# A change to a kernel

A Trainium2 kernel in raw Bass. Each change is traced through the code before it is run; then its result is given, and at the end why.

## The inputs

From the reference program:

~~~python
D_MODEL = 1024
BATCH = 1
SEQ = 512
DEPTH = 1
MLA_HEADS = 8
MLA_NOPE = 64
MLA_ROPE = 32
MLA_V = 64
MLA_Q_LORA = 512
MLA_KV_LORA = 256
DIL_HEADS = 8
DIL_HEAD_DIM = 64
DIL_PATTERNS = ((128, 1), (512, 4), (2048, 16))
DIL_WIDTH = DIL_HEADS * DIL_HEAD_DIM
MIX_WIDTH = MLA_HEADS * MLA_V + DIL_WIDTH
IN_COLS = MLA_Q_LORA + MLA_KV_LORA + MLA_ROPE + 3 * DIL_WIDTH
SPLITS = (MLA_Q_LORA,
          MLA_Q_LORA + MLA_KV_LORA,
          MLA_Q_LORA + MLA_KV_LORA + MLA_ROPE,
          MLA_Q_LORA + MLA_KV_LORA + MLA_ROPE + DIL_WIDTH,
          MLA_Q_LORA + MLA_KV_LORA + MLA_ROPE + 2 * DIL_WIDTH)
D_FF = 2816
CONV_WIDTH = 3
ROPE_THETA = 10000.0
EPS = 1e-6
Q_BLOCK = 128
NEG_INF = -1e30
DEPTH_2 = 2
MIX_WIDTH_2 = D_MODEL
DA_WIDTH = MIX_WIDTH_2 // 2
SC_WIDTH = MIX_WIDTH_2 // 4
LRU_WIDTH = MIX_WIDTH_2 - DA_WIDTH - SC_WIDTH
DA_HEAD_DIM = 64
DA_HEADS = DA_WIDTH // (2 * DA_HEAD_DIM)
NUM_BUCKETS = 32
MAX_DISTANCE = 128
SUBLN_EPS = 1e-5
SC_KERNEL = 3
def setup_inputs(seed=0):
    out = dict(first_inputs(seed))
    for name, value in second_inputs(seed + 1).items():
        if name != "x":
            out[name + "_2"] = value
    return out
def setup_inputs(seed=0):
    import zlib
    import numpy as np
    out = dict(_drawn_inputs(seed))
    spreads = {}
    factors = {'g_mix_norm': 5.883,
     'g_q_lat': 8.0,
     'g_kv_lat': 3.434,
     'g_mla_q_nope': 8.0,
     'g_mla_q_pe': 8.0,
     'g_mla_k_nope': 8.0,
     'g_mla_k_pe': 8.0,
     'g_dil_q': 8.0,
     'g_dil_k': 8.0,
     'b_conv': 4.054,
     'ffn1_norm_2': 4.244,
     'lam_k1_2': 5.199,
     'lam_k2_2': 8.0,
     'subln_gain_2': 20.081,
     'lru_conv_b_2': 113.392,
     'lru_ba_2': 200.0,
     'lru_bx_2': 200.0,
     'ffn2_norm_2': 6.284,
     'final_norm_2': 20.871,
     'lru_wa_2': 28.008,
     'lru_lambda_2': 25.312,
     'lru_conv_w_2': 8.0,
     'lru_wx_2': 8.0}
    for name, (base, spread) in spreads.items():
        noise = np.random.default_rng([zlib.crc32(name.encode()), seed]).standard_normal(out[name].shape)
        drawn = base * np.exp(spread * noise) if base else spread * noise
        out[name] = __import__('jax').numpy.asarray(drawn.astype(out[name].dtype))
    for name, factor in factors.items():
        out[name] = (out[name] * factor).astype(out[name].dtype)
    return out
~~~

## The kernel

This version passes the check below. Parts that the changes do not touch are left out, as marked.

~~~python
from contextlib import ExitStack
import math
import numpy as np
import concourse.bass as bass
from concourse import mybir
from concourse.alu_op_type import AluOpType as ALU
ACT = mybir.ActivationFunctionType
F32 = mybir.dt.float32
F32R = mybir.dt.float32r
I32 = mybir.dt.int32
P = 128
S = 512
D = 1024
DT = D // P
# ... lines 15 to 17 left out
UB = 16
LAYERS = 2
# ... lines 20 to 22 left out
ADA_EARLY = 8
U_ADA = 24
# ... lines 25 to 28 left out
def ffn_units(f):
# ... lines 30 to 32 left out
    return names + [("down" + f, 3 * c + part) for c in range(4) for part in range(3)]
# ... lines 34 to 41 left out
UNITS = split_units()
UNIT = {name: n for n, name in enumerate(UNITS)}
N_QB, N_KVB, N_WO = UNIT["qb", 0], UNIT["kvb", 0], UNIT["wo", 0]
# ... lines 45 to 51 stand in the diff
        out.append(name)
        out += [("ada", a) for a in ADA_AFTER.get(name, ())]
    return out
STREAM = stream_order()
AT = {name: v for v, name in enumerate(STREAM)}
U_PAD = 0
def stored_order():
    out = [("ada", a) for a in range(ADA_EARLY, U_ADA)]
# ... lines 60 to 69 left out
    at, n = {}, 0
# ... lines 71 to 73 left out
        at[name] = n
# ... lines 75 to 77 left out
    at, n = {}, 0
# ... lines 79 to 81 left out
        at[name] = n
        n += w
    return at, n
COL, NCOL = column_plan()
LCOL, NLCOL = layer_plan()
CONST = {name: n * P for n, name in enumerate(("ident", "ones", "perm64", "permq"))}
QAT = {3: (0, 0, 0), 2: (1, 0, 512), 0: (1, 384, 896), 1: (2, 0, 1024)}
# ... lines 89 to 100 left out
LOG_EXP = "natural_log_exp_and_others"
SUB_EPS = 1e-5
class Signals:
# ... lines 104 to 106 left out
    def inc(self, kind, *step, by=1):
        if kind not in self.sems:
            self.sems[kind] = self.ctx.enter_context(self.nc.semaphore("s_" + kind))
        self.count[kind] = self.count.get(kind, 0) + by
        if self.built:
            assert self.value[step] == (kind, self.count[kind]), (kind, step)
        else:
            assert step not in self.value, step
            self.value[step] = (kind, self.count[kind])
        return self.sems[kind], by
    def land(self, kind, *step):
        return self.inc(kind, *step, by=16)
    def at(self, *step):
        if not self.built:
            return None, 0
        kind, v = self.value[step]
        return self.sems[kind], v
# ... lines 124 to 128 left out
def build(nc, wstream, ada_in, x_in, pos_in, cols_in, layer_in, const_in, strip_in, bucket_in, rel_in, lru_in, y_out):
    scratch = nc.dram_tensor("bias_by_distance", (8, 640), F32, kind="Internal").ap()
    strips_dram = nc.dram_tensor("bias_strips", (8, P, S), F32, kind="Internal").ap()
    with ExitStack() as ctx:
        sig = Signals(nc, ctx)
        inc, land, at = sig.inc, sig.land, sig.at
# ... lines 135 to 141 left out
        raw = [place(f"raw{s}", [P, UB, P]) for s in range(2)]
# ... lines 143 to 145 left out
        ahi = place("ahi", [P, DT, S], F32R)
        alo = place("alo", [P, DT, S], F32R)
# ... lines 148 to 150 left out
        def region(name, tile, shape, dt=F32):
            return place(name, shape, dt, big + int(tile * TILE))
        const = place("const", [P, len(CONST) * P])
        cols = place("cols", [P, NCOL])
        lc = [place(f"lc{l}", [P, NLCOL]) for l in range(LAYERS)]
        bd = [place(f"bd{l}", [P, 4, P]) for l in range(LAYERS)]
        mod = place("mod", [P, 48])
        gcol = place("gcol", [P, 16])
        small = place("small", [P, 16])
# ... lines 160 to 163 left out
        lsmall = [place(f"lsmall{l}", [P, 32]) for l in range(LAYERS)]
        sq = [place(f"sq{s}", [P, S]) for s in range(2)]
        tmp = [place(f"tmp{s}", [P, S]) for s in range(4)]
        rstd = place("rstd", [P, S])
# ... lines 168 to 173 stand in the diff
        qn, qp, kn = region("qn", 17, [P, 4, S]), region("qp", 21, [P, 2, S]), region("kn", 4, [P, 4, S])
        qt, kt_ = region("qt", 9, [P, 8, S]), region("kt", 17, [P, 8, S])
        mla_out = [(region(f"mla_hi{i}", 9 + 2 * i, [P, S], F32R), region(f"mla_lo{i}", 10 + 2 * i, [P, S], F32R)) for i in range(4)]
        vt, zv = region("vt", 25, [P, 4, S]), region("zv", 17, [P, 4, S])
        sin_dil, cos_dq, cos_dk = (region(name, 29 + n, [P, S]) for n, name in enumerate(("sin_dil", "cos_dq", "cos_dk")))
        strip_row = region("strip_row", 32, [P, S])
        kv_hi, kv_lo = region("kv_hi", 33, [P, 2, S], F32R), region("kv_lo", 35, [P, 2, S], F32R)
        angles = [region("angle_dil", 34, [P, S]), region("angle_mla", 35, [P, S])]
        pos_i, rel = region("pos_i", 36, [1, S], I32), region("rel", 33, [32, 8])
        sin_mla, cos_q, cos_k = (region(name, 37 + n, [P, S]) for n, name in enumerate(("sin_mla", "cos_q", "cos_k")))
        onehot, dist = region("onehot", 38, [32, 2 * 640]), region("dist", 25, [8, 640])
        E = [region(f"E{s}", 33 + 2.5 * s, [P, PACKED]) for s in range(2)]
# ... lines 186 to 213 left out
        vtok2 = region("vtok2", 34.5, [P, 4, P])
        strip2 = [[region(f"strip{h}{m}", 35.5 + 2 * h + m, [P, S]) for m in range(2)] for h in range(2)]
        otok = tmp[0]
        W = [region(f"W{n}", 39.5 + n, [P, S]) for n in range(4)] + [tmp[3]]
        def C(name, w=P):
            return const[:, CONST[name]:CONST[name] + w]
        def col(name, j=0):
            return cols[:, COL[name] + j:COL[name] + j + 1]
        def lcol(l, name, j=0):
            return lc[l][:, LCOL[name] + j:LCOL[name] + j + 1]
        def bank(b, m=P, n=S, lo=0):
            return ps[lo:lo + m, b, 0:n]
# ... lines 226 to 231 stand in the diff
            if f == "c":
                return col("ffn1_0", j)
            return lcol(int(f[1]), "mix" if f[0] == "1" else "next", j)
# ... lines 235 to 267 left out
        def pe_program(pe):
            def mm3(out, s, b, m, rhi, rlo, start, stop, home=None):
                wh, wl = (w[:, b, 0:m] for w in home or (whi[s], wlo[s]))
                pe.matmul(out, wh, rhi, start=start, stop=False)
                pe.matmul(out, wl, rhi, start=False, stop=False)
                return pe.matmul(out, wh, rlo, start=False, stop=stop)
            def unit(u, banks, inputs, parts, order=range(DT), width=P):
                pe.wait_ge(*at("lo", u))
                for kt in order:
                    if inputs:
                        pe.wait_ge(*at(*inputs(kt)))
                    for m in range(2):
                        hi, lo = parts(kt)
                        ins = mm3(bank(banks[m]), u % 2, kt * 2 + m, P, hi, lo, kt == order[0], kt == order[-1], (hi_of(u), lo_of(u)))
                ins.then_inc(*inc("unit", "unit", u))
            def a_parts(kt):
                return ahi[:, kt, :], alo[:, kt, :]
            def total(b, key):
                pe.matmul(bank(b), C("ones"), rstd[:], start=True, stop=True).then_inc(*inc("total", "total", key))
            def total_last(key, last):
                pe.wait_ge(*at("added", key, DT - 2))
                pe.wait_ge(*at(last, 3))
# ... lines 290 to 302 stand in the diff
                for m in range(2):
                    for e in range(2):
                        ins = pe.matmul(ps[:, b, lo + m:lo + m + 1], part[:, e, P * m:P * (m + 1)], C("ones")[:, 0:1],
# ... lines 306 to 332 stand in the diff
                    ins = pe.matmul(ps[0:17, 3, :], sel[:, SEL_LQ:SEL_LQ + 17], sq[j % 2][:], start=(j == 0), stop=False)
# ... lines 334 to 345 stand in the diff
            unit(2, (0, 1), None, a_parts)
            for j in range(2, 4):
                lat_sum("q", j)
            def kv_weights(kt, e, at_, m):
                return tuple(by_heads(w[N_KVB % 2])[:, kt, e, at_:at_ + m] for w in (whi, wlo))
            def product(t):
                b = projected_bank(t)
                if t == "pe":
                    u, m = UNIT["z", 18], 96
                    blocks = [(whi[u % 2][:, 2 * kt, 0:m], wlo[u % 2][:, 2 * kt, 0:m], ahi[:, kt, :], alo[:, kt, :]) for kt in range(DT)]
# ... lines 356 to 379 left out
                ins.then_inc(*(inc("unit", "unit", u) if t in UNIT_ENDS else inc("tile_mm", "tile_mm", t)))
# ... lines 381 to 399 left out
            def turn(t):
                tile, rows, by, _, _ = source(t)
# ... lines 402 to 430 left out
            def head_scores(h, *free):
# ... lines 432 to 443 left out
                for i in Q_ORDER:
                    b, off, _ = QAT[i]
# ... lines 446 to 500 left out
                    ins.then_inc(*(inc("unit", "unit", u) if m else inc("tile_mm", "z_mm", j)))
# ... lines 502 to 580 left out
                    ins.then_inc(*(inc("unit", "unit", u) if c % 4 == 3 else inc("tile_mm", "wo_part", c)))
# ... lines 582 to 589 left out
                    ins.then_inc(*(inc("unit", "unit", u) if c % 4 == 3 else inc("tile_mm", "wo_rest", c)))
# ... lines 591 to 652 left out
                                ins.then_inc(*(inc("unit", "unit", u) if m else inc("tile_mm", "end_mm")))
# ... lines 654 to 752 left out
                    ins.then_inc(*(inc("unit", "unit", u) if c % 4 == 3 else inc("tile_mm", "out_part", l, c)))
# ... lines 754 to 765 left out
                        ins.then_inc(*(inc("unit", "unit", u) if c % 4 == 3 else inc("tile_mm", "out_rest", l, c)))
# ... lines 767 to 842 left out
        def act_program(act):
            def split(u):
                act.wait_ge(*at("raw", AT[UNITS[u]]))
                if u == N_UP:
                    act.wait_ge(*at("mix", HEADS - 1))
                elif u >= 2:
# ... lines 849 to 861 stand in the diff
                for m in range(2 if gain else 0):
                    j = j0 + m
                    act.wait_ge(*at(name, j))
                    if gain:
                        if j == 0 and banks_done:
                            act.wait_ge(*at(*banks_done))
                        act.activation(ahi[:, j, :], x[:, j, :], ACT.Copy, scale=gain(j)).then_inc(*inc("a_hi", "a_hi", sum_key, j))
                for m in range(2):
# ... lines 870 to 872 left out
                    act.activation(sq[m][:], x[:, j, :], ACT.Square).then_inc(*inc("x_sq", "x_sq", sum_key, j))
            def modulated(key, g, sh):
                for j in range(DT):
                    act.wait_ge(*at("scaled", key, j))
                    act.activation(ahi[:, j, :], tmp[j % 4][:], ACT.Identity, bias=mod[:, sh + j:sh + j + 1])\
                        .then_inc(*inc("a_hi", "a_hi", key, j))
            act.dma_start(cols[:], cols_in).then_inc(*land("d_cols", "cols"))
# ... lines 880 to 912 stand in the diff
                act.activation(a[:, 8:10], lc[l][:, LCOL["lambda"]:LCOL["lambda"] + 2], ACT.Abs).then_inc(*inc("decay_act", "decay_abs", l))
                act.wait_ge(*at("decay_abs", l))
# ... lines 915 to 930 stand in the diff
                act.activation(hi[:, j, :], bank(b), ACT.Copy, scale=col(gain, j)).then_inc(*inc("lat_hi", "lat_hi", kind, j))
                if j >= 2 or kind == "kv":
                    act.wait_ge(*at("lat_sum", "q", j - 2 if kind == "q" else j + 2))
                act.activation(sq[j % 2][:], bank(b), ACT.Square).then_inc(*inc("lat_sq", "lat_sq", kind, j))
# ... lines 935 to 937 left out
            for n, (cos, sin) in enumerate(((cos_dq, sin_dil), (cos_q, sin_mla))):
                act.wait_ge(*at("angle_ok", n))
                act.activation(sin[:], angles[n][:], ACT.Sin)
                act.activation(tmp[n][:], angles[n][:], ACT.Abs).then_inc(*inc("angle_abs", "angle_abs", n))
                act.wait_ge(*at("angle_abs", n))
                act.activation(cos[:], tmp[n][:], ACT.Sin, bias=HALF_PI, scale=-1.0).then_inc(*inc("table", "table", n))
# ... lines 944 to 946 left out
            def split_queries(g):
                u = N_QB + g
                act.wait_ge(*at("raw", AT["qb", g]))
                act.wait_ge(*at("unit", u - 2))
                for n, (a, b, lo, w) in enumerate(QUERY_PARTS):
                    act.activation(by_tile(whi[u % 2])[:, :, a:b].rearrange("p k (h d) -> p k h d", h=4),
                                   of_queries(raw[AT["qb", g] % 2], lo, w), ACT.Copy).then_inc(*inc("hi", *(("hi", u) if n else ("hi_q", u))))
# ... lines 954 to 957 left out
            def squares(t, rows, b):
# ... lines 959 to 963 left out
                act.activation(sq[n % 2][0:rows, :], bank(b, rows), ACT.Square).then_inc(*inc("tile", "tile", t))
            def projected(t):
                b = projected_bank(t)
                act.wait_ge(*(at("unit", UNIT_ENDS[t]) if t in UNIT_ENDS else at("tile_mm", t)))
                if t[0] == "v":
                    act.activation(vt[:, t[1], :], bank(b), ACT.Copy).then_inc(*inc("tile", "tile", t))
                else:
                    tile, rows, _, _, _ = source(t)
                    act.activation(tile, bank(b, rows), ACT.Copy)
                    squares(t, rows, b)
            def z_out(j, b):
                u = UNIT["z", 6 + j - j % 2]
                act.wait_ge(*(at("unit", u) if j % 2 else at("z_mm", j)))
# ... lines 977 to 979 left out
                else:
                    act.activation(zv[:, j - 8, :], bank(b), ACT.Copy).then_inc(*inc("tile", "tile", ("z", j)))
            def head_seed(kind, b, n, out, bias):
                act.wait_ge(*at("stat", {"q": ("qp", 1), "kv": ("kn", 3), "z": ("z", 7)}[kind]))
                act.activation(out[0:n, :], ps[0:n, b, :], ACT.Ln, bias=bias).then_inc(*inc("head_seed", "head_log", kind))
                act.wait_ge(*at("head_log", kind))
                act.activation(out[0:n, :], out[0:n, :], ACT.Exp, scale=-0.5).then_inc(*inc("head_seed", "head_seed", kind))
            def split_kv():
                act.wait_ge(*at("raw", AT["kvb", 0]))
                act.wait_ge(*at("unit", N_KVB - 2))
                for kt in range(2):
                    for e in range(2):
                        act.activation(by_heads(whi[N_KVB % 2])[:, kt, e, :].rearrange("p (h d) -> p h d", h=8),
                                       of_heads(raw[AT["kvb", 0] % 2])[:, kt, :, e, :], ACT.Copy).then_inc(*inc("hi", *(("hi", N_KVB) if kt and e else ("hi_kv", kt, e))))
# ... lines 994 to 1251 left out
            root(6, "end")
        def dve_program(dve):
            def split(u):
                dve.wait_ge(*at("hi", u))
                r = AT[UNITS[u]] % 2
                dve.tensor_tensor(lo_of(u)[:], raw[r][:], hi_of(u)[:].bitcast(F32), ALU.subtract).then_inc(*inc("lo_dve", "lo", u))
# ... lines 1258 to 1264 stand in the diff
                dve.tensor_tensor(sq[1][:], rstd[:], rstd[:], ALU.mult).then_inc(*inc("rstd", "seed_2", key))
                dve.wait_ge(*at("seed_2", key))
                dve.scalar_tensor_tensor(sq[1][:], bank(6), -0.5 / D, sq[1][:], ALU.mult, ALU.mult).then_inc(*inc("rstd", "seed_m", key))
                dve.wait_ge(*at("seed_m", key))
                dve.scalar_tensor_tensor(rstd[:], sq[1][:], 1.5, rstd[:], ALU.add, ALU.mult).then_inc(*inc("rstd", "rstd", key))
            def clear(key):
                dve.memset(rstd[:], D * 1e-6 / P).then_inc(*inc("clear", "clear", key))
            def add_square(key, j):
                dve.wait_ge(*at("x_sq", key, j))
                dve.wait_ge(*(at("added", key, j - 1) if j else at("clear", key)))
                dve.tensor_tensor(rstd[:], rstd[:], sq[j % 2][:], ALU.add).then_inc(*inc("added", "added", key, j))
            def residual(step, name, scale, gain, sum_key, j0):
                dve.wait_ge(*at(*step))
                if sum_key == "end" and j0 == DT - 2:
                    j = DT - 2
                    dve.scalar_tensor_tensor(x[:, j, :], bank(2), scale(j), x[:, j, :], ALU.mult, ALU.add).then_inc(*inc("x", name, j))
                    add_square("end", j)
                    dve.wait_ge(*at("unit", len(UNITS) - 1))
# ... lines 1283 to 1288 left out
                if gain:
                    for m in range(2):
                        j = j0 + m
                        dve.wait_ge(*at("a_hi", sum_key, j))
# ... lines 1293 to 1296 left out
            def modulated(key, root_key, n_gain, g, sh):
                dve.wait_ge(*at("rstd", root_key))
                dve.wait_ge(*at("gain", n_gain))
                for j in range(DT + 1):
                    if j < DT:
                        if j >= 4:
                            dve.wait_ge(*at("a", key, j - 4))
                        dve.scalar_tensor_tensor(tmp[j % 4][:], x[:, j, :], gcol[:, g + j:g + j + 1], rstd[:], ALU.mult, ALU.mult)\
                            .then_inc(*inc("scaled", "scaled", key, j))
                    if j > 0:
                        n = j - 1
                        dve.wait_ge(*at("a_hi", key, n))
                        dve.scalar_tensor_tensor(alo[:, n, :], tmp[n % 4][:], mod[:, sh + n:sh + n + 1], ahi[:, n, :].bitcast(F32),
                                                 ALU.add, ALU.subtract).then_inc(*inc("a", "a", key, n))
            def scaled_gain(n, g, c):
                dve.tensor_scalar(gcol[:, 8 * n:8 * n + 8], mod[:, c:c + 8], 1.0, None, ALU.add).then_inc(*inc("gain", "gain_1", n))
                dve.wait_ge(*at("gain_1", n))
                dve.tensor_tensor(gcol[:, 8 * n:8 * n + 8], gcol[:, 8 * n:8 * n + 8], cols[:, COL[g]:COL[g] + 8], ALU.mult)\
                    .then_inc(*inc("gain", "gain", n))
# ... lines 1316 to 1328 stand in the diff
                    else:
                        dve.wait_ge(*at("ada_part", a, kt - 2))
                        dve.scalar_tensor_tensor(y, w, c, y, ALU.mult, ALU.add).then_inc(*inc("ada_part", "ada_part", a, kt))
            def ada_out(a, b, lo):
                dve.wait_ge(*at("ada_mm", a))
                dve.tensor_tensor(mod[:, 2 * a:2 * a + 2], ps[:, b, lo:lo + 2], cols[:, COL["b_ada"] + 2 * a:COL["b_ada"] + 2 * a + 2], ALU.add)\
# ... lines 1335 to 1368 stand in the diff
            dve.scalar_tensor_tensor(dist[:, 512:640], ps[0:8, 1, 0:128], 8.0, onehot[0:8, 1152:1280], ALU.mult, ALU.add)\
                .then_inc(*inc("dist", "dist"))
            def latent(kind, j, b, hi, lo, gain):
                dve.wait_ge(*at("lat_sq", kind, j))
                dve.scalar_tensor_tensor(lo[:, j, :], bank(b), col(gain, j), hi[:, j, :].bitcast(F32), ALU.mult, ALU.subtract)\
                    .then_inc(*inc("lat_lo", "lat_lo", kind, j))
            def angle(n):
                a, m = angles[n][:], tmp[2 + n][:]
                dve.wait_ge(*at("angle", n))
                dve.wait_ge(*at("a", "first", DT - 1))
                dve.tensor_scalar(m, a, 1.0 / TWO_PI, MAGIC, ALU.mult, ALU.add).then_inc(*inc("angle", "turns_m", n))
                dve.wait_ge(*at("turns_m", n))
                dve.tensor_scalar(m, m, -MAGIC, None, ALU.add).then_inc(*inc("angle", "turns", n))
                dve.wait_ge(*at("turns", n))
                for i, c in enumerate((C1, C2, C3)):
                    dve.scalar_tensor_tensor(a, m, -c, a, ALU.mult, ALU.add).then_inc(*inc("angle", "reduced", n, i))
                    dve.wait_ge(*at("reduced", n, i))
                dve.tensor_scalar(a, a, 3.1415925, -3.1415925, ALU.min, ALU.max).then_inc(*inc("angle", "angle_ok", n))
# ... lines 1387 to 1409 left out
            for l in range(LAYERS):
                a = lsmall[l]
                dve.wait_ge(*at("decay_1", l))
                dve.tensor_scalar(a[:, 14:16], a[:, 10:12], -1.0, None, ALU.add).then_inc(*inc("decay", "decay_d", l))
# ... lines 1414 to 1416 left out
                dve.tensor_tensor(a[:, 14:16], a[:, 14:16], a[:, 16:18], ALU.add).then_inc(*inc("decay", "decay_n", l))
                dve.wait_ge(*at("decay_n", l))
                dve.reciprocal(a[:, 14:16], a[:, 14:16]).then_inc(*inc("decay", "decay_r", l))
                dve.wait_ge(*at("decay_ln", l))
                dve.tensor_tensor(a[:, 12:14], a[:, 12:14], a[:, 16:18], ALU.add).then_inc(*inc("decay", "decay_t0", l))
# ... lines 1422 to 1427 left out
                dve.tensor_tensor(a[:, 12:14], a[:, 12:14], a[:, 18:20], ALU.subtract).then_inc(*inc("decay", "decay_t3", l))
# ... lines 1429 to 1436 left out
            def sine(t):
                _, rows, _, _, sin = source(t)
# ... lines 1439 to 1451 left out
            def head(t, b):
                dve.wait_ge(*at("scale", t))
                tile, rows, _, _, _ = source(t)
# ... lines 1455 to 1872 left out
            root("end")
            dve.wait_ge(*at("rstd", "end"))
            for j in range(DT):
                dve.wait_ge(*at("x_sq", "end", j))
                dve.scalar_tensor_tensor(x[:, j, :], x[:, j, :], col("final", j), rstd[:], ALU.mult, ALU.mult).then_inc(*inc("y", "y", j))
# ... lines 1878 to 1883 stand in the diff
            pool.memset(own[:], 1.0).then_inc(*inc("constants", "own_clear"))
            pool.wait_ge(*at("own_clear"))
            pool.memset(sel[:, SEL_LQ:SEL_LQ + 16], 1e-6 / 512)
# ... lines 1887 to 1895 left out
            pool.wait_ge(*at("sel"))
            pool.wait_ge(*at("const"))
            pool.tensor_tensor(own[0:10, 3:4], C("ident")[0:10, 8:9], C("ident")[0:10, 9:10], ALU.add).then_inc(*inc("constants", "own_a"))
# ... lines 1899 to 1904 stand in the diff
            pool.dma_start(strips_dram, bass.AP(tensor=scratch.tensor, offset=P - 1, ap=[[640, 8], [-1, P], [1, S]]))\
                .then_inc(*land("d_strips", "strips"))
            def rotate(t):
                tile, rows, _, cos, _ = source(t)
                n = TURNED.index(t)
                pool.wait_ge(*at("turned_t", t))
                pool.wait_ge(*at("cosines", 0 if t[0] == "z" else 1))
                pool.tensor_tensor(tile, tile, cos[0:rows, :], ALU.mult).then_inc(*inc("rotated", "cos_t", t))
# ... lines 1913 to 1919 stand in the diff
            for t in ("pe", ("qp", 0), ("qp", 1)):
                rotate(t)
            pool.wait_ge(*at("head", ("qp", 1)))
            pool.dma_start(kt_[64:96, :, :], kpe[64:96, :].unsqueeze(1).broadcast_to([32, 8, S])).then_inc(*land("d_kpe", "k_pe"))
# ... lines 1924 to 1926 left out
            pool.dma_start(strip_row[:], strip_in[1]).then_inc(*land("d_dil", "strip", 1))
            def strip(l, h, m):
                pool.wait_ge(*at("strips"))
                pool.dma_start(strip2[h % 2][m][:], strips_dram[2 * h + m]).then_inc(*land(f"d_strip{h % 2}{m}", "strip2", l, h, m))
            def feed_forward(f):
                if f == "c":
                    return
                for i in range(HALF):
                    for m in range(2):
                        pool.wait_ge(*at("silu", f, i, m))
                        pool.tensor_tensor(tmp[m][:], tmp[m][:], rstd[:], ALU.mult).then_inc(*inc("silu_r", "silu_r", f, i, m))
# ... lines 1938 to 1963 left out
        def sp_program(sp):
            def load(v):
                name, slot, sem = STREAM[v], raw[v % 2], f"ld{v % 2}"
                if v >= 2:
                    gone = STREAM[v - 2]
                    sp.wait_ge(*(at("ada_part", gone[1], DT - 1) if gone[0] == "ada" else at("lo", UNIT[gone])))
                if name[0] == "wo" or name[0][:4] == "wout":
                    pair, half = name[1] % 2, name[1] // 2 if name[0] == "wo" else 1 - name[1] // 2
                    for n in range(2):
                        sp.dma_start(slot[:, 8 * n:8 * n + 8, :], wstream[STORED["w_o" + name[0][2:], 2 * pair + n]][:, 8 * half:8 * half + 8, :])\
# ... lines 1974 to 1981 stand in the diff
                load(v)
            for j, n in ((0, 2), (2, 2), (4, 2), (6, 1), (7, 1)):
                sp.wait_ge(*at("y", j + n - 1))
                sp.dma_start(y_out[:, j:j + n, :], x[:, j:j + n, :]).then_inc(*land(f"d_side{j}", "out", j))
            for j in (0, 2, 4, 6, 7):
                sp.wait_ge(*at("out", j))
        programs = ((sp_program, nc.sync), (act_program, nc.scalar), (pe_program, nc.tensor), (dve_program, nc.vector),
                    (pool_program, nc.gpsimd))
        for program, _ in programs:
# ... lines 1991 to 1993 left out
        for program, engine in programs:
# ... lines 1995 to 2003 left out
def wide_order(n, first=0):
# ... lines 2005 to 2008 left out
        for part in range(3):
# ... lines 2010 to 2022 left out
    for kt in range(DT):
# ... lines 2024 to 2049 left out
def columns_of(plan, n, vectors):
    out = np.zeros((P, n), np.float32)
    for name, a in vectors.items():
        a = np.asarray(a).reshape(-1)
        w = -(-a.size // P)
        full = np.zeros(w * P, a.dtype)
# ... lines 2056 to 2058 left out
def constants():
    ident = np.eye(P)
    ones = np.ones((P, P))
# ... lines 2062 to 2089 left out
def kernel(**inputs):
# ... lines 2091 to 2097 left out
    cols = columns_of(COL, NCOL, {
# ... lines 2099 to 2143 left out
~~~

## The check

Each version is built for the chip and then run in the instruction-level simulator with its race detector on. The run must end, and the outputs must be finite and agree with the reference within bounds. A version can fail by a data race, a semaphore race, a deadlock, NaN or inf, wrong values, a read of memory that it has not written, or a refusal by the build. The simulator fills memory that was never written with NaN and refuses most reads of bytes that still belong to an earlier tile.

## Change 1, to the kernel above

~~~diff
--- before.py
+++ after.py
@@ -45,7 +45,8 @@
 N_GATE, N_UP = UNIT["gatec", 0], UNIT["upc", 0]
 ADA_AFTER = {("qb", 0): (8,), ("qb", 1): (9,), ("kvb", 0): (10,), ("z", 6): (11,), ("z", 8): (12, 13),
              ("z", 10): (14, 15), ("z", 12): (16, 17), ("z", 14): (18, 19)} | {("upc", 2 * n + 2): (20 + n,) for n in range(4)}
-BY_DVE = (1, 3, 5, 6, 7) + tuple(range(ADA_EARLY, U_ADA))
+BY_DVE = tuple(range(ADA_EARLY, U_ADA))
+EARLY = (0, 4, 1, 5, 2, 6, 3, 7)
 def stream_order():
     out = []
     for name in UNITS:
@@ -168,6 +169,8 @@
         stat = [place(f"stat{s}", [P, 16]) for s in range(4)]
         ps = ctx.enter_context(nc.psum_tensor("ps", [P, 8, S], F32))
         early = region("early", 0, [P, ADA_EARLY, UB, P])
+        c32 = region("c32", 33.25, [P, DT, 32])
+        part = [region(f"part{i}", 40 + 0.5 * i, [P, 2 * P]) for i in range(2)]
         lat_hi, lat_lo = region("lat_hi", 0, [P, 4, S], F32R), region("lat_lo", 4, [P, 4, S], F32R)
         zq, zk = region("zq", 0, [P, 4, S]), region("zk", 4, [P, 4, S])
         kpe = region("kpe", 8, [P, S])
@@ -226,6 +229,7 @@
         EPS, HALF_PI = small[:, 0:1], small[:, 2:3]
         ONE = small[:, 3:4]
         SILU_C = small[:, 8:16]
+        ONE_32ND = small[:, 4:5]
         def ffn_scale(f, j):
             return mod[:, 40 + j:41 + j] if f == "c" else 0.5
         def ffn_gain(f, j):
@@ -290,13 +294,34 @@
                 pe.matmul(bank(6), C("ones"), rstd[:], start=True, stop=False)
                 pe.wait_ge(*at("x_sq", key, DT - 1))
                 pe.matmul(bank(6), C("ones"), sq[1][:], start=False, stop=True).then_inc(*inc("total", "total", key))
+            def ada_rows(a):
+                k = EARLY.index(a)
+                pe.wait_ge(*at("early", a))
+                if k:
+                    pe.wait_ge(*at("ada_copy", EARLY[k - 1]))
+                for kt in range(DT):
+                    g = 32 * (kt % 4)
+                    ins = pe.matmul(ps[g:g + 32, 0, 0:2 * P], c32[:, kt, :], early[:, a, 2 * kt:2 * kt + 2, :].rearrange("p b n -> p (b n)"),
+                                    start=(kt < 4), stop=(kt >= 4))
+                ins.then_inc(*inc("ada_rows", "ada_rows", a))
             def ada_columns(a):
-                pe.wait_ge(*at("early", a))
+                k = EARLY.index(a)
+                pe.wait_ge(*at("ada_copy", a))
+                if k:
+                    pe.wait_ge(*at("mod", EARLY[k - 1]))
                 for m in range(2):
-                    for kt in range(DT):
-                        ins = pe.matmul(ps[:, 7, 2 * a + m:2 * a + m + 1], early[:, a, kt * 2 + m, :], SILU_C[:, kt:kt + 1],
-                                        start=(kt == 0), stop=(kt == DT - 1))
+                    ins = pe.matmul(ps[:, 2, 2 * a + m:2 * a + m + 1], part[k % 2][:, P * m:P * m + P], ONE_32ND, start=True, stop=True)
                 ins.then_inc(*inc("ada_mm", "ada_mm", a))
+            def x_sum(j):
+                pe.wait_ge(*at("x_sq", "x", j))
+                pe.matmul(bank(3), C("ones"), sq[j % 2][:], start=(j == 0), stop=(j == DT - 1))\
+                    .then_inc(*(inc("x_sum", "x_sum", j) if j < DT - 1 else inc("total", "total", "x")))
+            def first(kts):
+                for kt in kts:
+                    pe.wait_ge(*at("a", "first", kt))
+                    for m in range(2):
+                        ins = mm3(bank(4 + m), 0, kt * 2 + m, P, ahi[:, kt, :], alo[:, kt, :], kt == 0, kt == DT - 1)
+                return ins
             def ada_sums(a, b, lo):
                 pe.wait_ge(*at("ada_part", a, DT - 1))
                 part = acc(a)[:].rearrange("p (e n) -> p e n", e=2)
@@ -306,27 +331,52 @@
                                         start=(e == 0), stop=(e == 1))
                 ins.then_inc(*inc("ada_mm", "ada_mm", a))
             pe.wait_ge(*at("silu_c"))
-            ada_columns(0)
+            ada_rows(0)
             pe.wait_ge(*at("const"))
             pe.wait_ge(*at("pos_f"))
-            pe.matmul(bank(2), C("ones")[0:1, :], tmp[1][0:1, :], start=True, stop=True).then_inc(*inc("pos", "pos"))
+            pe.matmul(bank(1), C("ones")[0:1, :], tmp[1][0:1, :], start=True, stop=True).then_inc(*inc("pos", "pos"))
+            ada_columns(0)
+            x_sum(0)
+            x_sum(1)
+            ada_rows(4)
+            x_sum(2)
+            x_sum(3)
+            ada_columns(4)
+            x_sum(4)
+            x_sum(5)
+            ada_rows(1)
+            x_sum(6)
+            x_sum(7)
+            ada_columns(1)
+            ada_rows(5)
+            for _ in range(3):
+                pe.matmul(bank(7), C("ones"), x[:, 0, :], start=True, stop=True)
+            ada_columns(5)
+            ada_rows(2)
+            pe.wait_ge(*at("lo", 0))
+            first((0,))
             ada_columns(2)
-            ada_sums(1, 7, 2)
-            for j in range(DT):
-                pe.wait_ge(*at("x_sq", "x", j))
-                pe.matmul(bank(3), C("ones"), sq[j % 2][:], start=(j == 0), stop=(j == DT - 1))\
-                    .then_inc(*(inc("x_sum", "x_sum", j) if j < DT - 1 else inc("total", "total", "x")))
+            ada_rows(6)
+            first((1,))
+            ada_columns(6)
+            first((2,))
+            ada_rows(3)
+            first((3,))
+            ada_columns(3)
+            ada_rows(7)
+            first((4,))
+            ada_columns(7)
+            first((5, 6, 7)).then_inc(*inc("unit", "unit", 0))
+            pe.wait_ge(*at("angle", 1))
             for l in range(LAYERS):
                 pe.wait_ge(*at("lam_products", l))
-                ins = pe.matmul(ps[:, 6, 2 * l:2 * l + 2], C("ones")[0:64, :], lsmall[l][0:64, 0:2], start=True, stop=True)
+                ins = pe.matmul(ps[:, 1, 2 * l:2 * l + 2], C("ones")[0:64, :], lsmall[l][0:64, 0:2], start=True, stop=True)
             ins.then_inc(*inc("lam_sum", "lam_sum"))
-            ada_columns(4)
-            ada_sums(3, 7, 6)
             pe.wait_ge(*at("onehot"))
+            pe.wait_ge(*at("ada_copy", 7))
             pe.matmul(ps[0:8, 0, :], rel[:], onehot[:, 0:512], start=True, stop=True)
+            pe.wait_ge(*at("lam_exp"))
             pe.matmul(ps[0:8, 1, 0:128], rel[:], onehot[:, 512:640], start=True, stop=True).then_inc(*inc("dist_mm", "dist_mm"))
-            for a in (5, 6, 7):
-                ada_sums(a, 7, 2 * a)
             def lat_sum(kind, j):
                 pe.wait_ge(*at("lat_sq", kind, j))
                 if kind == "q":
@@ -334,12 +384,9 @@
                 else:
                     ins = pe.matmul(ps[0:10, 2, :], sel[:, SEL_LKV:SEL_LKV + 10], sq[j % 2][:], start=(j == 0), stop=False)
                 ins.then_inc(*inc("lat_sum", "lat_sum", kind, j))
-            unit(0, (4, 5), lambda kt: ("a", "first", kt), a_parts)
-            pe.wait_ge(*at("lam_exp"))
-            pe.wait_ge(*at("mod_early"))
             unit(1, (6, 7), None, a_parts)
             pe.wait_ge(*at("sel"))
-            pe.wait_ge(*at("total_read", "x"))
+            pe.wait_ge(*at("rstd", "x"))
             for j in range(2):
                 lat_sum("q", j)
             pe.wait_ge(*at("dist"))
@@ -849,13 +896,10 @@
                     act.wait_ge(*at("unit", u - 2))
                 act.activation(hi_of(u)[:], raw[AT[UNITS[u]] % 2][:], ACT.Copy).then_inc(*inc("hi", "hi", u))
             def root(b, key):
-                if key == "x":
-                    act.wait_ge(*at("total", key))
-                    act.activation(rstd[:], bank(b), ACT.Sqrt, bias=EPS, scale=1.0 / D).then_inc(*inc("total_read", "total_read", key))
-                    return
-                act.preload_act_table_set(LOG_EXP)
+                if key != "x":
+                    act.preload_act_table_set(LOG_EXP)
                 act.wait_ge(*at("total", key))
-                act.activation(rstd[:], bank(b), ACT.Ln, scale=1.0 / D).then_inc(*inc("total_read", "mean_log", key))
+                act.activation(rstd[:], bank(b), ACT.Ln, bias=EPS if key == "x" else 0.0, scale=1.0 / D).then_inc(*inc("total_read", "mean_log", key))
                 act.wait_ge(*at("mean_log", key))
                 act.activation(rstd[:], rstd[:], ACT.Exp, scale=-0.5).then_inc(*inc("total_read", "total_read", key))
             def residual(name, gain, sum_key, banks_done, j0=0):
@@ -880,33 +924,61 @@
             act.dma_start(pos_i[:], pos_in).then_inc(*land("d_pos", "pos_i"))
             act.dma_start(const[:, 0:2 * P], const_in[:, 0:2 * P]).then_inc(*land("d_const", "const"))
             act.dma_start(const[:, 2 * P:4 * P], const_in[:, 4 * P:6 * P]).then_inc(*land("d_perm", "perm"))
-            act.dma_start(x[:], x_in).then_inc(*land("d_x", "x"))
+            act.dma_start(x[:, 4:8, :], x_in[:, 4:8, :]).then_inc(*land("d_x", "x", 1))
             for l in range(LAYERS):
                 act.dma_start(lc[l][:], layer_in[l]).then_inc(*land("d_lc", "lc", l))
             act.dma_start(rel[:], rel_in).then_inc(*land("d_hot", "rel"))
             act.dma_start(onehot[:], bucket_in[0:32, 0:1280]).then_inc(*land("d_hot", "onehot"))
             act.wait_ge(*at("smalls"))
             act.wait_ge(*at("cols"))
+            act.activation(c32[:], cols[:, COL["c"]:COL["c"] + 8].unsqueeze(2).broadcast_to([P, DT, 32]), ACT.Silu)
             act.activation(SILU_C, cols[:, COL["c"]:COL["c"] + 8], ACT.Silu).then_inc(*inc("silu_c", "silu_c"))
+            act.preload_act_table_set(LOG_EXP)
             for n, (name, lo, w) in enumerate((("g_q", 0, 64), ("g_q", 64, 32), ("g_k", 0, 64), ("freq_mla", 64, 32))):
                 for i in range(P // w):
                     ins = act.activation(gains[w * i:w * i + w, n:n + 1], col(name)[lo:lo + w], ACT.Copy)
             ins.then_inc(*inc("gains", "gains"))
-            act.wait_ge(*at("x"))
             for j in range(DT):
+                if j % 4 == 0:
+                    act.wait_ge(*at("x", j // 4))
                 if j >= 2:
                     act.wait_ge(*at("x_sum", j - 2))
                 act.activation(sq[j % 2][:], x[:, j, :], ACT.Square).then_inc(*inc("x_sq", "x_sq", "x", j))
             act.dma_start(strip_row[:], strip_in[0]).then_inc(*land("d_strip", "strip", 0))
             for l in range(LAYERS):
                 act.dma_start(bd[l][:], lru_in[l]).then_inc(*land("d_bd", "bd", l))
+            root(3, "x")
+            def ada_copy(a):
+                k = EARLY.index(a)
+                act.wait_ge(*at("ada_rows", a))
+                act.wait_ge(*at("ada_mm", EARLY[k - 2]))
+                act.activation(part[k % 2][:], ps[:, 0, 0:2 * P], ACT.Copy).then_inc(*inc("ada_copy_act", "ada_copy", a))
+            def first(j):
+                act.wait_ge(*at("xr", j))
+                act.wait_ge(*at("gain0", j // 2))
+                act.activation(ahi[:, j, :], tmp[j % 4][:], ACT.Identity, bias=mod[:, j:j + 1], scale=gcol[:, j:j + 1])\
+                    .then_inc(*inc("a_hi", "a_hi", "first", j))
+            split(0)
+            first(0)
+            first(1)
+            ada_copy(2)
+            first(2)
+            first(3)
+            ada_copy(6)
             act.wait_ge(*at("perm"))
             for name, by, gain in (("k", "permq", "g_k"), ("dq", "perm64", "g_dq"), ("dk", "perm64", "g_dk")):
                 act.activation(turn_by[name][:], C(by), ACT.Copy, scale=col(gain))
+            first(4)
+            ada_copy(3)
+            first(5)
+            ada_copy(7)
             act.wait_ge(*at("turn_clear"))
             for i in range(4):
                 ins = act.activation(turn_by["q"][32 * i:32 * i + 32, 32 * i:32 * i + 32], C("permq")[64:96, 64:96], ACT.Copy, scale=col("g_q")[64:96])
             ins.then_inc(*inc("turn_by", "turn_by"))
+            first(6)
+            first(7)
+            split(1)
             for l in range(LAYERS):
                 a = lsmall[l]
                 act.wait_ge(*at("lc", LAYERS - 1))
@@ -915,16 +987,12 @@
                 act.activation(a[:, 8:10], a[:, 8:10], ACT.Exp, scale=-1.0).then_inc(*inc("decay_act", "decay_e", l))
             act.wait_ge(*at("lam_sum"))
             for l in range(LAYERS):
-                ins = act.activation(lsmall[l][:, 2:4], ps[:, 6, 2 * l:2 * l + 2], ACT.Exp)
+                ins = act.activation(lsmall[l][:, 2:4], ps[:, 1, 2 * l:2 * l + 2], ACT.Exp)
             ins.then_inc(*inc("decay_act", "lam_exp"))
             for l in range(LAYERS):
                 a = lsmall[l]
                 act.wait_ge(*at("decay_1", l))
                 act.activation(a[:, 12:14], a[:, 10:12], ACT.Ln).then_inc(*inc("decay_act", "decay_ln", l))
-            root(3, "x")
-            for u in range(2):
-                split(u)
-            modulated("first", 0, 0)
             def latent(kind, j, b, hi, gain, u=None):
                 if u is not None:
                     act.wait_ge(*at("unit", u))
@@ -1258,7 +1326,12 @@
             def root(key):
                 dve.wait_ge(*at("total_read", key))
                 if key == "x":
-                    dve.reciprocal(rstd[:], rstd[:]).then_inc(*inc("rstd", "rstd", key))
+                    dve.tensor_scalar(sq[0][:], bank(3), -0.5 / D, -0.5e-6, ALU.mult, ALU.add).then_inc(*inc("rstd", "mean", key))
+                    dve.tensor_tensor(sq[1][:], rstd[:], rstd[:], ALU.mult).then_inc(*inc("rstd", "seed_2", key))
+                    dve.wait_ge(*at("seed_2", key))
+                    dve.tensor_tensor(sq[1][:], sq[1][:], sq[0][:], ALU.mult).then_inc(*inc("rstd", "seed_m", key))
+                    dve.wait_ge(*at("seed_m", key))
+                    dve.scalar_tensor_tensor(rstd[:], sq[1][:], 1.5, rstd[:], ALU.add, ALU.mult).then_inc(*inc("rstd", "rstd", key))
                     return
                 if key not in ("wo", "end"):
                     dve.wait_ge(*at("added", key, DT - 1))
@@ -1316,13 +1389,12 @@
             def ada_acc(a):
                 k = BY_DVE.index(a)
                 part = acc(a)[:].rearrange("p (e n) -> p e n", e=2)
-                dve.wait_ge(*(at("early", a) if a < ADA_EARLY else at("raw", AT["ada", a])))
+                dve.wait_ge(*at("raw", AT["ada", a]))
                 dve.wait_ge(*at("silu_c"))
                 if k >= 2:
                     dve.wait_ge(*at("ada_mm", BY_DVE[k - 2]))
                 for kt in range(DT):
-                    w = (early[:, a, 2 * kt:2 * kt + 2, :] if a < ADA_EARLY else raw[AT["ada", a] % 2][:, 2 * kt:2 * kt + 2, :])\
-                        .rearrange("p b n -> p (b n)")
+                    w = raw[AT["ada", a] % 2][:, 2 * kt:2 * kt + 2, :].rearrange("p b n -> p (b n)")
                     c, y = SILU_C[:, kt:kt + 1], part[:, kt % 2, :]
                     if kt < 2:
                         dve.tensor_scalar(y, w, c, None, ALU.mult).then_inc(*inc("ada_part", "ada_part", a, kt))
@@ -1335,34 +1407,73 @@
                     .then_inc(*inc("mod", "mod", a))
             dve.wait_ge(*at("pos_i"))
             dve.tensor_copy(tmp[1][0:1, :], pos_i[:]).then_inc(*inc("pos_f", "pos_f"))
-            ada_acc(1)
+            def ada_copy(a):
+                k = EARLY.index(a)
+                dve.wait_ge(*at("ada_rows", a))
+                dve.tensor_copy(part[k % 2][:], ps[:, 0, 0:2 * P]).then_inc(*inc("ada_copy", "ada_copy", a))
+            def first_gain(n):
+                dve.wait_ge(*at("mod", 4 + n))
+                dve.scalar_tensor_tensor(gcol[:, 2 * n:2 * n + 2], mod[:, 8 + 2 * n:10 + 2 * n], 1.0, cols[:, COL["g_mix"] + 2 * n:COL["g_mix"] + 2 * n + 2],
+                                         ALU.add, ALU.mult).then_inc(*inc("gain", "gain0", n))
+            def first_full(j):
+                dve.wait_ge(*at("xr", j))
+                dve.wait_ge(*at("gain0", j // 2))
+                dve.wait_ge(*(at("a", "first", j - 2) if j >= 2 else at("rstd", "x")))
+                dve.tensor_scalar(sq[j % 2][:], tmp[j % 4][:], gcol[:, j:j + 1], mod[:, j:j + 1], ALU.mult, ALU.add).then_inc(*inc("full", "full", j))
+            def first_low(j):
+                dve.wait_ge(*at("full", j))
+                dve.wait_ge(*at("a_hi", "first", j))
+                dve.tensor_tensor(alo[:, j, :], sq[j % 2][:], ahi[:, j, :].bitcast(F32), ALU.subtract).then_inc(*inc("a", "a", "first", j))
+            ada_copy(0)
             dve.wait_ge(*at("pos"))
             dve.wait_ge(*at("gains"))
             for n, f in enumerate((col("freq_dil"), gains[:, 3:4])):
-                dve.tensor_scalar(angles[n][:], bank(2), f, None, ALU.mult).then_inc(*inc("angle", "angle", n))
-            ada_acc(3)
+                dve.tensor_scalar(angles[n][:], bank(1), f, None, ALU.mult).then_inc(*inc("angle", "angle", n))
+            ada_out(0, 2, 0)
+            ada_copy(4)
+            ada_out(4, 2, 8)
+            first_gain(0)
+            ada_copy(1)
+            ada_out(1, 2, 2)
+            root("x")
+            ada_copy(5)
+            ada_out(5, 2, 10)
+            first_gain(1)
+            first_full(0)
+            first_full(1)
+            split(0)
+            first_low(0)
+            first_full(2)
+            first_low(1)
+            first_full(3)
+            ada_out(2, 2, 4)
+            first_low(2)
+            first_low(3)
+            ada_out(6, 2, 12)
+            first_gain(2)
+            first_full(4)
+            first_full(5)
+            first_low(4)
+            ada_out(3, 2, 6)
+            first_low(5)
+            ada_out(7, 2, 14)
+            first_gain(3)
+            first_full(6)
+            first_full(7)
+            first_low(6)
+            first_low(7)
+            split(1)
             for l in range(LAYERS):
                 dve.wait_ge(*at("lc", LAYERS - 1))
                 for n in range(2):
                     ins = dve.tensor_tensor(lsmall[l][0:64, n:n + 1], lcol(l, "lam", 2 * n)[0:64], lcol(l, "lam", 2 * n + 1)[0:64], ALU.mult)
                 ins.then_inc(*inc("lam_products", "lam_products", l))
                 dve.tensor_tensor(lsmall[l][:, 6:7], lcol(l, "subln"), lcol(l, "sub_scale"), ALU.mult)
-            ada_acc(5)
             for l in range(LAYERS):
                 a = lsmall[l]
                 dve.wait_ge(*at("decay_e", l))
                 dve.tensor_scalar(a[:, 10:12], a[:, 8:10], 1.0, None, ALU.add).then_inc(*inc("decay", "decay_1", l))
                 dve.tensor_scalar(a[:, 18:20], lc[l][:, LCOL["lambda"]:LCOL["lambda"] + 2], 0.0, None, ALU.min)
-            root("x")
-            for a in (6, 7):
-                ada_acc(a)
-            dve.wait_ge(*at("ada_mm", 7))
-            dve.tensor_tensor(mod[:, 0:16], ps[:, 7, 0:16], cols[:, COL["b_ada"]:COL["b_ada"] + 16], ALU.add).then_inc(*inc("mod", "mod_early"))
-            dve.wait_ge(*at("mod_early"))
-            scaled_gain(0, "g_mix", 8)
-            split(0)
-            modulated("first", "x", 0, 0, 0)
-            split(1)
             dve.wait_ge(*at("dist_mm"))
             dve.wait_ge(*at("onehot"))
             dve.scalar_tensor_tensor(dist[:, 0:512], ps[0:8, 0, :], 8.0, onehot[0:8, 640:1152], ALU.mult, ALU.add)
@@ -1878,6 +1989,7 @@
         def pool_program(pool):
             pool.memset(small[:, 0:1], 1e-6)
             pool.memset(small[:, 2:3], math.pi / 2)
+            pool.memset(small[:, 4:5], 1.0 / 32)
             pool.memset(small[:, 3:4], 1.0).then_inc(*inc("constants", "smalls"))
             pool.memset(turn_by["q"][:], 0.0).then_inc(*inc("constants", "turn_clear"))
             pool.memset(sel[:], 0.0).then_inc(*inc("constants", "sel_clear"))
@@ -1899,6 +2011,11 @@
             pool.wait_ge(*at("own_a"))
             pool.tensor_scalar(KV_EPS, own[0:10, 3:4], 1e-6 - 1e-12, 1e-12, ALU.mult, ALU.add)
             pool.tensor_scalar(Q_EPS, C("ident")[0:17, 16:17], 1e-6 - 1e-12, 1e-12, ALU.mult, ALU.add).then_inc(*inc("constants", "own"))
+            pool.wait_ge(*at("rstd", "x"))
+            for j in range(DT):
+                if j >= 4:
+                    pool.wait_ge(*at("a", "first", j - 4))
+                pool.tensor_tensor(tmp[j % 4][:], x[:, j, :], rstd[:], ALU.mult).then_inc(*inc("xr", "xr", j))
             pool.wait_ge(*at("dist"))
             pool.dma_start(scratch, dist[:]).then_inc(*land("d_scratch", "scratch"))
             pool.wait_ge(*at("scratch"))
@@ -1913,7 +2030,7 @@
                 pool.wait_ge(*at("sin", t))
                 pool.wait_ge(*at("cos_t", t))
                 pool.tensor_tensor(tile, tile, tmp[n % 2][0:rows, :], ALU.add).then_inc(*inc("rotated", "roped", t))
-            pool.wait_ge(*at("mod_early"))
+            pool.wait_ge(*at("mod", 7))
             pool.tensor_copy(rows[0:17, :].rearrange("p (r n) -> p r n", n=64), C("ident")[0:17, 0:16].unsqueeze(2).broadcast_to([17, 16, 64]))
             pool.tensor_copy(rows_4[0:17, :].rearrange("p (r n) -> p r n", n=32), C("ident")[0:17, 8:17].unsqueeze(2).broadcast_to([17, 9, 32]))\
                 .then_inc(*inc("rows", "rows"))
@@ -1974,8 +2091,9 @@
                             .then_inc(*(land(sem, "raw", v) if n else land(sem, "raw_half", v)))
                 else:
                     sp.dma_start(slot[:], wstream[STORED[name]]).then_inc(*land(sem, "raw", v))
-            for a in range(ADA_EARLY):
-                if a == 6:
+            sp.dma_start(x[:, 0:4, :], x_in[:, 0:4, :]).then_inc(*land("d_x0", "x", 0))
+            for a in EARLY:
+                if a == 2:
                     load(0)
                 sp.dma_start(early[:, a], ada_in[a]).then_inc(*land(f"d_side{a}", "early", a))
             for v in range(1, len(STREAM)):
~~~

### Trace

1. Hunks in order.
- `BY_DVE` keeps only the late parts. `EARLY = (0,4,1,5,2,6,3,7)` is new.
- New regions: `c32` at tile 33.25, and `part[i]` at 40 and 40.5, each [P, 256] fp32.
- `ONE_32ND` = `small[:, 4:5]`.
- PE: `ada_rows` (bank 0, quadrants 0 to 3), `ada_columns` (bank 2), `x_sum` (bank 3), `first` (banks 4 and 5), pos and lambda sums in bank 1, three dummy products in bank 7.
- ACT: `root("x")` becomes Ln then Exp. The x load is split, `c32` is written, and `ada_copy` and `first` are added.
- DVE: a Newton step in `root`, then `ada_copy`, `first_gain`, `first_full`, `first_low`, `ada_out` in bank 2. Bank 7 and `mod_early` go.
- Pool: memset of `small[:, 4:5]`, and a loop writing `tmp[j % 4]` as `xr`.
- SP: the first half of x, then the early loads in `EARLY` order, with `load(0)` before a = 2.

2. The unit of `region` is needed. `TILE` is not printed, but neighbours fix it. `early` has 8*16*128*4 = 65536 bytes at tile 0, with `strip_row` at tile 32, giving 2048. `qn` [P,4,S] at 17 with `qp` at 21 says the same: 8192/4 = 2048.

3. Where does `c32` lie? 8*32*4 = 1024 bytes, so tiles 33.25 to 33.75. `rel` at 33 has 8*4 = 32 bytes, ending below 33.25. `angles` start at 34, and `early` ends at 32. Nothing printed that is live this early overlaps it.

4. Where does `part` lie? 256*4 = 1024 bytes each: `part[0]` covers 40 to 40.5 and `part[1]` covers 40.5 to 41. The neighbour is `onehot = region("onehot", 38, [32, 2 * 640])`: 1280*4 = 5120 bytes = 2.5 tiles, so 38 to 40.5. Columns 1024 to 1279 of `onehot`, on partitions 0 to 31, are exactly the bytes of `part[0]` there.

5. Is that part of `onehot` in use at the time? `act.dma_start(onehot[:], bucket_in[0:32, 0:1280])` writes all 1280 columns. The readers are `dist[:, 0:512]`, which takes `onehot[0:8, 640:1152]`, and `dist[:, 512:640]`, which takes `onehot[0:8, 1152:1280]`. Both run on DVE after `dist_mm`, after all eight early parts. So columns 1024 to 1279 are live from the load until then.

6. Is the first write of `part[0]` ordered against that load? `ada_copy(0)` on DVE has k = 0 and waits only for `ada_rows` 0. PE reaches that through `silu_c` and `early` 0. `silu_c` follows waits for `smalls` and `cols`. DVE's own earlier wait is `pos_i`. None is a wait on `onehot`. ACT issues the load before computing `silu_c`, but issue is not landing: by the Trainium skill's DMA page the data has landed only when the full increment of its semaphore has been waited for. The first waits for `onehot` are PE's, after `lam_sum`, and DVE's, before `dist`. Both come after `ada_copy(0)` in every chain. The DMA write and the DVE write to the same bytes are therefore unordered.

7. What do later writes do? `part[0]` takes k = 0, 2, 4, 6: DVE for a = 0 and 1, ACT for a = 2 and 3. PE reads it in `ada_columns(0)`, again possibly while the load lands. Even with the load first, `onehot[0:8, 1024:1280]` holds row sums of the last copy (a = 3) when `dist` reads it, so columns 384 to 639 of `dist` would be biased wrongly. `dist` feeds `scratch` and the strips.

8. Are the `part` slots otherwise safe? DVE's `ada_copy(1)` reuses slot 0 after `ada_out(0)`, which waited for `ada_mm` 0. ACT's copy of a = 2 (k = 4) waits for `ada_mm` of `EARLY[2]` = 1. Its copy of a = 7 (k = 7) waits for that of 6. These close.

9. Bank 0: `ada_rows(4)` waits for `ada_copy` 0, and the last, 7, precedes `dist_mm`, which waits for `ada_copy` 7. Four products with start=True each clear their own quadrant and kt 4 to 7 add to it. Bank 2: each `ada_columns` waits for `mod` of the previous part, so PE never writes while DVE reads; start=True clears bits, not data. Bank 1: the lambda sums wait for `angle` 1 and `dist_mm` waits for `lam_exp`.

10. Bank 3: DVE's `mean` reads after `total_read`, so ACT has finished; PE's `lat_sum` into it waits for `rstd` "x". `sq[0]`, written by `mean`, is read two ops later after `seed_2`, a later count of the same semaphore. `sq` was last read by PE for `total`. In order.

11. Values: 32 equal copies of each row in four quadrants, summed with 1/32, give the whole sum: (32/32) over four quadrants of partial sums. The Newton step computes r*(1.5 - 0.5*m*r*r), m including 1e-6. Both fit.

12. Could the new order deadlock? Trip j = 0: Pool's `xr` 0 needs `rstd`, `gain0` 0 needs `mod` 4, and PE's wait for `lo` 0 needs DVE's `split(0)`, which comes after `first_full(1)` and `ada_out(5)`, served by the earlier `ada_columns(5)`. Middle: ACT's `first(4)` needs `gain0` 2 from `mod` 6. PE reaches `ada_columns(6)` once `mod` 2 is given, before DVE waits for it. Last: `ada_columns(7)` needs `ada_copy` 7 after ACT's `first(5)`, which needs only `gain0` 2 and `xr` 5, then `first(6)` follows `mod` 7. No cycle. Pool's `tmp[j % 4]` waits for `a` of j - 4, past both readers.

13. Weighing. The overlap of `part[0]` with columns 1024 to 1279 of `onehot` is fixed by addresses, and no wait orders the load against `ada_copy(0)`. The unordered accesses exist on every schedule and come first. The spoiled bias follows, and would give wrong values if the race went unreported. With the race detector on, the forecast is a data race on SBUF between the `onehot` DMA and the copy into `part[0]`.

Verdict before the run: it fails with a data race (chance of passing: 4 in 100).

### Result

The version failed with a data race.

~~~text
RaceCondition: Single-core race (core 0)
WRITE(part0_88) without proper synchronization with prior op WRITE(onehot_123) that updates s_d_hot to 32, but this WRITE only waited on s_d_hot >= 0. The prior op is SDMA packets on HWDGE queue of Activation (qActDynamicHW) engines 0,1,2,3,4,5,6,7,8,9,10,11,12,13,14,15 (#8 on engine 0).
Prior Instruction I-663 : ACT DMACopy out=[dt.float32@onehot_123_set:[[1280, 32], [1, 1280]]] in=[dt.float32@bucket_in_set:[[1408, 32], [1, 1280]]] queue=qActDynamicHW mode=Copy oob_is_err=True cce_op=AluOpType.bypass single_packet=False ant_dge_precooked=True  update:S[s_d_hot]+=16
Current Instruction I-15512 : DVE TensorCopy wait:S[s_ada_rows]>=1 out=[dt.float32@part0_88_set:[[256, 128], [1, 256]]] in=[dt.float32@ps_set:[[4096, 128], [1, 256]]]  update:S[s_ada_copy]++1
~~~

## Trying a fix

Steps 4 to 6 found this fault: `part[0]` at tile 40 shares its bytes with columns 1024 to 1279 of `onehot`, whose load raises `s_d_hot` to 32 unawaited by the DVE copy. A repair needs disjoint bytes; tile 37, idle until `sin_mla`, holds both slots.

~~~diff
--- before.py
+++ after.py
@@ -171,5 +171,5 @@
         early = region("early", 0, [P, ADA_EARLY, UB, P])
         c32 = region("c32", 33.25, [P, DT, 32])
-        part = [region(f"part{i}", 40 + 0.5 * i, [P, 2 * P]) for i in range(2)]
+        part = [region(f"part{i}", 37 + 0.5 * i, [P, 2 * P]) for i in range(2)]
         lat_hi, lat_lo = region("lat_hi", 0, [P, 4, S], F32R), region("lat_lo", 4, [P, 4, S], F32R)
         zq, zk = region("zq", 0, [P, 4, S]), region("zk", 4, [P, 4, S])
~~~

The two slots now fill tiles 37 to 38, between the end of `pos_i` and the start of `onehot`, so the load no longer meets them. The next printed early owner, `sin_mla`, is written after `angle_ok` 1, which DVE gives after `ada_out(7)` has waited for the last product reading `part`. An unprinted region at tile 37, or a second fault behind the first, remains possible; the address gap makes passing likely. Chance of passing: 83 in 100.

The patched version passed the check.

The pass confirms that the two slots no longer meet the `onehot` load; the patched version was not run on a chip. The patch cures the fault by address and gives up no part of the change. Disjoint bytes are not the only possible repair: holding the `onehot` load until the last read of `part[0]` would also order the two, though that was not run. A wait before the first copy alone would not do, because the copies would still spoil the table before `dist` reads it. Calling tile 37 "idle until `sin_mla`" was partly a guess, since some regions are left out; the pass bears it out for the simulator. `angle_ok` 1 already orders the reuse.

## Why change 1 failed

Deciding rule, from the Trainium skill's DMA page: data is known to have landed only once the full semaphore increment has been waited for, so issuing the load earlier on ACT orders nothing. Before the change, no printed write touched the tail of `onehot` ahead of the first wait for its load, so the load raced with none of them; the place of `acc`, which the early parts 1, 3, 5, 6 and 7 then used, is in left-out lines.

A chip could be harmed (not run). If the load lands last, PE can read table values in `ada_columns(0)`. If it lands first, the later copies still spoil `onehot[0:8, 1024:1280]` before `dist` reads it.

The trace in hindsight. The forecast was right. Steps 4 and 6 decided it: the overlap of `part[0]` with the tail of `onehot`, and the missing wait. The message confirms the pair, with the DVE copy as the current access.

Step 2 inferred `TILE` from neighbours, as its line is left out.

To carry over. When a change places a new buffer at a fixed offset, turn the shapes of neighbouring regions into byte ranges, and for any overlap find an order, directly or through a chain of waits: either the neighbour's load and its last read come before the new buffer's first write, or the neighbour's load comes after the new buffer's last use.
